# A change to a kernel

A Trainium2 kernel in Tile. Each change is traced through the code before it is run; then its result is given, and at the end why.

## The inputs

From the reference program:

~~~python
D_MODEL = 2048
BATCH = 1
SEQ = 256
DEPTH = 1
MLA_HEADS = 8
QK_NOPE = 128
QK_ROPE = 64
V_HEAD = 128
Q_LORA = 512
KV_LORA = 512
ROPE_THETA = 10000.0
Q_BLOCK = 128
GDN_HEADS = 8
GDN_DK = 128
GDN_DV = 128
CONV_WIDTH = 4
CHUNK = 64
GDN_QK = GDN_HEADS * GDN_DK
GDN_V = GDN_HEADS * GDN_DV
CONV_CH = 2 * GDN_QK + GDN_V
D_FF = ((8 * D_MODEL // 3 + 255) // 256) * 256
EPS = 1e-6
IN_SIZES = (Q_LORA, KV_LORA, QK_ROPE, GDN_QK, GDN_QK, GDN_V, GDN_V, GDN_HEADS, GDN_HEADS, 2 * D_MODEL)
IN_WIDTH = Q_LORA + KV_LORA + QK_ROPE + 2 * GDN_QK + 2 * GDN_V + 2 * GDN_HEADS + 2 * D_MODEL
GRID_W = 64
MIX_WIDTH = D_MODEL
CONV_WIDTH_2 = MIX_WIDTH // 2
NA_HEADS = 16
NA_HEAD_DIM = (MIX_WIDTH - CONV_WIDTH_2) // NA_HEADS
NA_WIDTH = NA_HEADS * NA_HEAD_DIM
CONV_KERNEL = 31
WIN_ROWS_MAX = 8
WIN_COLS = 16
D_FF_2 = 4 * D_MODEL
IN_COLS = 2 * CONV_WIDTH_2 + 3 * NA_WIDTH
RMS_EPS = 1e-6
LN_EPS = 1e-5
NEG_INF = -1e30
_drawn_inputs = setup_inputs
def setup_inputs(seed=0):
    out = dict(first_inputs(seed))
    for name, value in second_inputs(seed + 1).items():
        if name != "x":
            out[name + "_2"] = value
    return out
def setup_inputs(seed=0):
    import zlib
    import numpy as np
    out = dict(_drawn_inputs(seed))
    spreads = {}
    factors = {'b_ada': 4.874,
     'norm_mix': 8.0,
     'norm_ffn': 8.0,
     'q_a_norm': 8.0,
     'kv_a_norm': 8.0,
     'gdn_norm': 8.0,
     'b_dw_2': 4.215,
     'conv_ln_b_2': 7.949,
     'rpb_2': 8.0}
    for name, (base, spread) in spreads.items():
        noise = np.random.default_rng([zlib.crc32(name.encode()), seed]).standard_normal(out[name].shape)
        drawn = base * np.exp(spread * noise) if base else spread * noise
        out[name] = jnp.asarray(drawn.astype(out[name].dtype))
    for name, factor in factors.items():
        out[name] = (out[name] * factor).astype(out[name].dtype)
    return out
~~~

## The kernel

This version passes the check below. Parts that the changes do not touch are left out, as marked.

~~~python
from contextlib import ExitStack
import numpy as np
import concourse.bass as bass
import concourse.tile as tile
from concourse import mybir
F32 = mybir.dt.float32
F32R = mybir.dt.float32r
I32 = mybir.dt.int32
AF = mybir.ActivationFunctionType
ALU = mybir.AluOpType
AX = mybir.AxisListType
P = 128
T = 256
D = 2048
KT = D // P
NH = 8
UNIT = 1024
KGROUPS = ((0, 1), (2, 3), (4, 5, 6, 7), (8, 9, 10, 11), (12, 13, 14, 15))
HGROUPS = (range(0, 16), range(16, 32), range(32, 44))
DFF = 5632
EPS = 1e-6
NEG = -1e30
_VEC = {}
_off = 0
for _n, _w in (("c", 16), ("norm_mix", 16), ("norm_ffn", 16), ("b_ada", 96), ("final_norm", 16),
               ("pre_mix", 16), ("post_mix", 16), ("pre_mlp", 16), ("post_mlp", 16), ("q_a", 4),
               ("kv_a", 4), ("conv_w", 96), ("gdn_norm", 1), ("w_dw", 248), ("b_dw", 8),
               ("ln_g", 8), ("ln_b", 8), ("invf", 1), ("dt", 8), ("alog", 8), ("sel", 1)):
# ... lines 29 to 32 left out
def _const_array():
    i = np.arange(P)
# ... lines 35 to 37 left out
    rot = np.zeros((P, P), np.float32)
# ... lines 39 to 43 left out
    out["causal"] = np.where(c <= s, 0.0, NEG)
# ... lines 45 to 47 left out
    out["lv1t"] = out["lv0"].T
    return np.concatenate([np.asarray(out[n], np.float32) for n in CONSTS], axis=1)
def _blocks(w, order, width=P):
    k, n = w.shape
    t = w.reshape(k // P, P, n // width, width)
    ks = np.array([o[0] for o in order])
    cs = np.array([o[1] for o in order])
    per = UNIT // width
    assert len(order) % per == 0
    t = t[ks, :, cs, :].reshape(len(order) // per, per, P, width)
    return np.ascontiguousarray(t.transpose(0, 2, 1, 3)).reshape(len(order) // per, P, UNIT)
def _cols(v):
    return np.ascontiguousarray(v.reshape(-1, P).T)
def layout(I):
    I = {k: np.asarray(v) for k, v in I.items()}
    A = {}
    A["x"] = np.ascontiguousarray(I["x"][0].T.reshape(KT, P, T))
    A["pos"] = np.ascontiguousarray(np.broadcast_to(I["positions"][0][None, :], (P, T)))
    invf = (np.float32(1.0) / np.power(np.float32(10000.0), np.arange(0, 64, 2, dtype=np.float32) / np.float32(64.0)))
    sel = np.zeros((P, 1), np.float32)
    sel[::32] = 1.0
    vec = {
        "c": _cols(I["c"][0]), "norm_mix": _cols(I["norm_mix"][0]), "norm_ffn": _cols(I["norm_ffn"][0]),
        "b_ada": _cols(I["b_ada"][0]), "final_norm": _cols(I["final_norm"]),
        "pre_mix": _cols(I["pre_mix_g_2"][0]), "post_mix": _cols(I["post_mix_g_2"][0]),
        "pre_mlp": _cols(I["pre_mlp_g_2"][0]), "post_mlp": _cols(I["post_mlp_g_2"][0]),
        "q_a": _cols(I["q_a_norm"][0]), "kv_a": _cols(I["kv_a_norm"][0]),
        "conv_w": I["conv_w"][0].reshape(4, 24, P).transpose(2, 1, 0).reshape(P, 96),
        "gdn_norm": I["gdn_norm"][0].reshape(P, 1),
        "w_dw": I["w_dw_2"][0].reshape(31, 8, P).transpose(2, 1, 0).reshape(P, 248),
        "b_dw": _cols(I["b_dw_2"][0]), "ln_g": _cols(I["conv_ln_g_2"][0]), "ln_b": _cols(I["conv_ln_b_2"][0]),
        "invf": np.tile(invf, 4)[:, None], "dt": np.broadcast_to(I["dt_bias"][0], (P, 8)),
        "alog": np.broadcast_to(I["A_log"][0], (P, 8)), "sel": sel,
    }
    A["vec"] = np.ascontiguousarray(np.concatenate([vec[n] for n in _VEC], axis=1), dtype=np.float32)
    A["const"] = _const_array()
    wa = I["w_ada"][0]
    pairs = []
    for q in range(8):
        pairs += [wa[:, D + 256 * q:D + 256 * q + 256], wa[:, 256 * q:256 * q + 256]]
# ... lines 88 to 102 stand in the diff
        parts += [uq[:, h, 128:], uq[:, h + 1, 128:], uq[:, h, :128], uq[:, h + 1, :128]]
    A["wuq"] = _blocks(np.concatenate(parts, 1), [(k, c) for c in range(12) for k in range(4)])
    ukv = I["w_ukv"][0].reshape(512, 8, 2, 128)
# ... lines 106 to 122 stand in the diff
    inside = (w[None] >= cs[:, None]) & (w[None] < cs[:, None] + 16)
    dr = r[None] - r[:, None] + 7
    dc = np.clip(w[None] - w[:, None], -15, 15) + 15
    bias = np.where(inside, I["rpb_2"][0][:, dr, dc], np.float32(NEG)).astype(np.float32)
    A["bias"] = np.ascontiguousarray(bias.reshape(16, 2, P, T).transpose(0, 2, 1, 3)).reshape(16, P, 2 * T)
    return A
def emit(nc, tc, st, a, tap=None, mark=None):
    V, S, G, PE = nc.vector, nc.scalar, nc.gpsimd, nc.tensor
    tap = tap or (lambda name, t: None)
# ... lines 132 to 147 stand in the diff
    def one(name, shape, dt=F32):
        return sb.tile(list(shape), dt, tag=name, name=name, bufs=1)
    vec = one("vec", (P, NVEC))
    S.dma_start(vec, a["vec"])
    const = one("const", (P, P * len(CONSTS)))
    cn = {n: const[:, P * i:P * i + P] for i, n in enumerate(CONSTS)}
    ident = cn["ident"]
    def vc(name, i=0, n=1):
# ... lines 156 to 161 stand in the diff
        def unit(self):
            raw = tl("raw", (P, UNIT))
            nc.sync.dma_start(raw, self.src[self.u])
            self.u += 1
            return raw
        def next(self):
            if self.i == UNIT:
                raw = self.unit()
                self.hi, self.lo = tl("hi", (P, UNIT), F32R), tl("lo", (P, UNIT), F32R)
# ... lines 171 to 176 stand in the diff
    def proj(out, stream, xs, first=True, last=True):
        n = len(xs)
        for i, (xh, xl) in enumerate(xs):
            wh, wl = stream.next()
# ... lines 181 to 186 stand in the diff
            wh, wl = stream.next()
            for j, out in enumerate(outs):
                sl = slice(P * j, P * j + P)
                PE.matmul(out, xh[:, sl], wh, start=(i == 0), stop=False)
                PE.matmul(out, xh[:, sl], wl, start=False, stop=False)
                PE.matmul(out, xl[:, sl], wh, start=False, stop=(i == n - 1))
    def split(tag, src, scale=None):
        h, l = tl(tag, dt=F32R), tl(tag, dt=F32R)
        if scale is None:
            S.activation(h, src, AF.Copy)
            V.tensor_tensor(l, src, h.bitcast(F32), op=ALU.subtract)
        else:
            S.activation(h, src, AF.Copy, scale=scale)
            V.scalar_tensor_tensor(l, src, scale, h.bitcast(F32), op0=ALU.mult, op1=ALU.subtract)
        return h, l
    def newton(src, n, mul, eps, post=None):
        v, y, t = sm(n), sm(n), sm(n)
        i1 = sm(n, I32)
        V.tensor_scalar(v, src, mul, eps, op0=ALU.mult, op1=ALU.add)
        V.tensor_scalar(i1, v.bitcast(I32), 1, None, op0=ALU.logical_shift_right)
        V.tensor_scalar(y.bitcast(I32), i1, -1, 0x5F3759DF, op0=ALU.mult, op1=ALU.add)
        for _ in range(3):
            V.tensor_tensor(t, y, y, op=ALU.mult)
            V.scalar_tensor_tensor(t, t, -0.5, v, op0=ALU.mult, op1=ALU.mult)
            V.scalar_tensor_tensor(y, t, 1.5, y, op0=ALU.add, op1=ALU.mult)
# ... lines 212 to 232 stand in the diff
    def bcast_sb(r):
        p = ps("ax")
        bcast(p, r)
        t = tl("rb")
        S.activation(t, p, AF.Copy)
        return t
    mv = one("mv", (P, 96))
# ... lines 240 to 248 stand in the diff
            PE.matmul(p[32 * g:32 * g + 32, :], cact[:, k:k + 1].to_broadcast([P, 32]), w[:, o:o + 512],
                      start=(k < 4), stop=(k >= KT - 4), tile_position=(0, 32 * g))
# ... lines 251 to 260 stand in the diff
                V.tensor_scalar(s, w[:, o:o + 512], cact[:, 0:1], None, op0=ALU.mult)
# ... lines 262 to 267 stand in the diff
            PE.matmul(q[:, i:i + 1], s[:, P * i:P * i + P], rhs, start=True, stop=True)
        for i, n in ((0, 2), (2, 2)):
            c = chunks[i]
            V.tensor_tensor(mv[:, c:c + n], q[:, i:i + n], vc("b_ada", c, n), op=ALU.add)
    tc_ = sm(16)
    S.activation(tc_, vc("c", 0, 16), AF.Tanh, scale=0.5)
    V.scalar_tensor_tensor(tc_, tc_, 1.0, vc("c", 0, 16), op0=ALU.add, op1=ALU.mult)
    V.tensor_scalar(cact, tc_, 0.5, None, op0=ALU.mult)
    x = []
    ss = SumSq()
    for k in range(KT):
        t = tl("Y")
        S.dma_start(t, a["x"][k])
        x.append(t)
# ... lines 282 to 288 stand in the diff
        t = tl("ca")
        V.scalar_tensor_tensor(t, src, g, rb, op0=ALU.mult, op1=ALU.mult)
        h, l = tl("H", dt=F32R), tl("H", dt=F32R)
        S.activation(h, t, AF.Identity, bias=mv[:, sh:sh + 1])
        V.scalar_tensor_tensor(l, t, mv[:, sh:sh + 1], h.bitcast(F32), op0=ALU.add, op1=ALU.subtract)
        return h, l
    mark("gates")
# ... lines 296 to 331 stand in the diff
        PE.transpose(pt[:, P * j:P * j + P], misc[:, P * j:P * j + P], ident)
    lg = one("lg", (P, 2, 16))
    V.tensor_copy(lg, pt.rearrange("p (j c) -> p j c", j=2)[:, :, 64:80])
    beta, g, ab, nb, ex, u, ln = [one(n, (P, 2, 8)) for n in ("beta", "g", "ab", "nb", "ex", "u", "ln")]
    S.activation(beta, lg[:, :, 0:8], AF.Tanh, scale=0.5)
    V.tensor_scalar(beta, beta, 0.5, 0.5, op0=ALU.mult, op1=ALU.add)
    V.tensor_tensor(g, lg[:, :, 8:16], vc("dt", 0, 8)[:, None, :].to_broadcast([P, 2, 8]), op=ALU.add)
    V.tensor_scalar(nb, g, -1.0, None, op0=ALU.mult)
    V.tensor_tensor(ab, g, nb, op=ALU.max)
    S.activation(ex, ab, AF.Exp, scale=-1.0)
    V.tensor_scalar(u, ex, 1.0, None, op0=ALU.add)
    S.activation(ln, u, AF.Ln)
    V.scalar_tensor_tensor(nb, u, -1.0, ex, op0=ALU.add, op1=ALU.subtract)
    V.reciprocal(ab, u)
    V.tensor_tensor(nb, nb, ab, op=ALU.mult)
    V.tensor_tensor(ln, ln, nb, op=ALU.subtract)
    V.scalar_tensor_tensor(g, g, 0.0, ln, op0=ALU.max, op1=ALU.add)
    ea = sm(8)
    S.activation(ea, vc("alog", 0, 8), AF.Exp)
    V.tensor_scalar(ea, ea, -1.0, None, op0=ALU.mult)
    V.tensor_tensor(g, g, ea[:, None, :].to_broadcast([P, 2, 8]), op=ALU.mult)
    pg = ps("ax")
    PE.matmul(pg[:, 0:16], cn["tri"], g.rearrange("p j c -> p (j c)"), start=True, stop=True)
    PE.matmul(pg[:, 16:32], cn["blk"], g.rearrange("p j c -> p (j c)"), start=True, stop=True)
    cum, kdf, bef = [one(n, (P, 2, 8)) for n in ("cum", "kdf", "bef")]
    f16 = lambda t: t.rearrange("p j c -> p (j c)")
    V.tensor_copy(f16(cum), pg[:, 0:16])
    V.tensor_tensor(f16(kdf), pg[:, 16:32], f16(cum), op=ALU.subtract)
    S.activation(kdf, kdf, AF.Exp)
    S.activation(bef, cum, AF.Exp)
    V.tensor_tensor(bef, bef, beta, op=ALU.mult)
    hb = one("hb", (P, 2, 8))
    V.tensor_scalar(hb, beta, 0.5, None, op0=ALU.mult)
    tap("beta", beta)
    tap("g", g)
    yb = []
    def conv4(c):
        p = ps("ps")
        proj(p, wq, h)
        up = tl("up", (P, T + 32))
        G.memset(up[:, 0:3], 0.0)
        S.activation(up[:, 3:3 + T], p, AF.Copy)
        y = tl("s2")
        V.tensor_scalar(y, up[:, 0:T], vc("conv_w", 4 * c), None, op0=ALU.mult)
        for i in range(1, 4):
            V.scalar_tensor_tensor(y, up[:, i:i + T], vc("conv_w", 4 * c + i), y, op0=ALU.mult, op1=ALU.add)
        t = tl("th")
        S.activation(t, y, AF.Tanh, scale=0.5)
        V.scalar_tensor_tensor(y, t, 1.0, y, op0=ALU.add, op1=ALU.mult)
        return y
    def tile_pair(p, lhs, rhs):
        for j in range(2):
            sl = slice(P * j, P * j + P)
            PE.matmul(p[:, sl], lhs[:, sl], rhs[:, sl], start=True, stop=True)
    def head(hd):
        mark(f"h{hd}.conv")
# ... lines 388 to 393 stand in the diff
            S.activation(t, s, AF.Square)
            sq.append(t)
        r = newton(tok_sums(sq), 4, 0.25, EPS)
        rs = sm(4)
        V.tensor_scalar(rs[:, 0:2], r[:, 0:2], 0.5 * P ** -0.5, None, op0=ALU.mult)
        V.tensor_scalar(rs[:, 2:4], r[:, 2:4], 0.5, None, op0=ALU.mult)
        qn, kn = tl("qk"), tl("qk")
        for s, d, i in ((q2, qn, 0), (k2, kn, 2)):
            p = ps("ax")
            bcast(p, rs[:, i:i + 2])
            V.tensor_tensor(d, p, s, op=ALU.mult)
        mark(f"h{hd}.dec")
        kbe, kdc, vb = tl("kbe"), tl("kdc"), tl("vb")
        p = ps("ax")
        for j in range(2):
            PE.transpose(p[:, P * j:P * j + P], kn[:, P * j:P * j + P], ident)
        for j in range(2):
            sl = slice(P * j, P * j + P)
            S.activation(kbe[:, sl], p[:, sl], AF.Copy, scale=bef[:, j, hd:hd + 1])
            S.activation(kdc[:, sl], p[:, sl], AF.Copy, scale=kdf[:, j, hd:hd + 1])
        p = ps("ax")
        for j in range(2):
            PE.transpose(p[:, P * j:P * j + P], v2[:, P * j:P * j + P], ident)
        for j in range(2):
            sl = slice(P * j, P * j + P)
            S.activation(vb[:, sl], p[:, sl], AF.Copy, scale=hb[:, j, hd:hd + 1])
        p = ps("ax")
        for j in range(2):
            PE.matmul(p[:, P * j:P * j + P], g[:, j, hd:hd + 1].to_broadcast([P, P]), cn["tri"], start=True, stop=True)
        eg = tl("eG")
        S.activation(eg, p, AF.Exp)
        dT, dL = tl("de"), tl("de")
        for j in range(2):
            sl = slice(P * j, P * j + P)
            V.tensor_scalar(dT[:, sl], p[:, sl], cum[:, j, hd:hd + 1], 0.0, op0=ALU.subtract, op1=ALU.min)
            V.tensor_scalar(dL[:, sl], p[:, sl], cum[:, j, hd:hd + 1], 0.0, op0=ALU.subtract, op1=ALU.max)
        S.activation(dT, dT, AF.Exp)
        S.activation(dL, dL, AF.Exp, scale=-1.0)
        qe = tl("qe")
        G.tensor_tensor(qe, qn, eg, op=ALU.mult)
        b2 = lambda m: m[:, None, :].to_broadcast([P, 2, P])
        v3 = lambda t: t.rearrange("p (j c) -> p j c", j=2)
        G.tensor_tensor(v3(dT), v3(dT), b2(cn["tri"]), op=ALU.mult)
        L, aT = tl("L"), tl("aT")
        p = ps("ax")
        tile_pair(p, kn, kn)
        for j in range(2):
            sl = slice(P * j, P * j + P)
            V.scalar_tensor_tensor(L[:, sl], p[:, sl], beta[:, j, hd:hd + 1], dL[:, sl], op0=ALU.mult, op1=ALU.mult)
        p = ps("ax")
        tile_pair(p, kn, qn)
        V.tensor_tensor(aT, p, dT, op=ALU.mult)
        mark(f"h{hd}.inv")
        Y, Tm, Xm = tl("tx"), tl("tx"), tl("tx")
        p = ps("ax")
        for j in range(2):
            PE.matmul(p[:, P * j:P * j + P], L[:, P * j:P * j + P], ident, start=True, stop=True)
        V.tensor_tensor(v3(Y), v3(p), b2(cn["lv0"]), op=ALU.mult)
        G.tensor_tensor(v3(Tm), b2(ident), v3(Y), op=ALU.subtract)
        G.tensor_tensor(v3(Xm), v3(L), b2(cn["lv1t"]), op=ALU.mult)
        G.tensor_tensor(v3(Xm), b2(ident), v3(Xm), op=ALU.subtract)
        for lv in range(1, 6):
            Y = tl("tx")
            p = ps("ax")
            tile_pair(p, L, Tm)
            V.tensor_tensor(v3(Y), v3(p), b2(cn[f"lv{lv}"]), op=ALU.mult)
            p = ps("ax")
            tile_pair(p, Xm, Y)
            Tn = tl("tx")
            V.tensor_tensor(Tn, Tm, p, op=ALU.subtract)
            if lv < 5:
                p = ps("ax")
                tile_pair(p, Y, Xm)
                Xn = tl("tx")
                V.tensor_tensor(Xn, Xm, p, op=ALU.subtract)
                Xm = Xn
            Tm = Tn
        wT = tl("wT")
        p = ps("ax")
        tile_pair(p, kbe, Tm)
        S.activation(wT, p, AF.Copy, scale=-1.0)
        mark(f"h{hd}.rec")
        O = ps("O")
        vn = tl("vn")
        Sm = None
        for n in range(4):
            j, r0 = n // 2, 64 * (n % 2)
# ... lines 481 to 487 stand in the diff
            S.activation(vn[R, Cj], pv[R, :], AF.Copy)
            if n:
# ... lines 490 to 496 stand in the diff
                    V.tensor_copy(Sn, pS)
                else:
                    V.scalar_tensor_tensor(Sn, Sm, eg[:, 64 * n + 63:64 * n + 64], pS, op0=ALU.mult, op1=ALU.add)
                Sm = Sn
        mark(f"h{hd}.out")
# ... lines 502 to 508 stand in the diff
        V.scalar_tensor_tensor(og, p, 0.5, og, op0=ALU.mult, op1=ALU.mult)
        tap(f"yb{hd}", og)
        yb.append(split("Y", og))
# ... lines 512 to 517 stand in the diff
        ss = SumSq()
        xs = []
        for i in range(4):
            p = ps("ps")
# ... lines 522 to 528 stand in the diff
    S.dma_start(pos, a["pos"])
    ang, nr = tl("ca"), tl("ca")
    V.tensor_copy(ang, pos)
    V.tensor_scalar(ang, ang, vc("invf"), None, op0=ALU.mult)
    V.tensor_scalar(nr, ang, float(np.float32(1.0 / (2 * np.pi))), 12582912.0, op0=ALU.mult, op1=ALU.add)
    V.tensor_scalar(nr, nr, -12582912.0, None, op0=ALU.add)
    rest = 2 * np.pi
    for bits in (6.28125, None, None):
        if bits is None:
            m, e = np.frexp(rest)
            bits = float(np.ldexp(np.round(np.ldexp(m, 11)), e - 11))
        V.scalar_tensor_tensor(ang, nr, -bits, ang, op0=ALU.mult, op1=ALU.add)
        rest -= bits
# ... lines 542 to 548 stand in the diff
    V.tensor_scalar(nr, nr, -1.0, float(np.float32(np.pi / 2)), op0=ALU.mult, op1=ALU.add)
    S.activation(cos, nr, AF.Sin)
    def rope(dst, src, n):
        p = ps("ax")
        PE.matmul(p[:n], cn["rot"][:n, :n], src, start=True, stop=True)
        t = tl("th")
# ... lines 555 to 561 stand in the diff
    V.tensor_copy(kpe[64:128], kpe[0:64])
    mark("mla.v")
    wuv, wuq, wuk = Stream("wuv", 512), Stream("wuq"), Stream("wuk")
    vt = [[tl("H") for _ in range(4)] for _ in range(2)]
    for c in range(2):
        outs = [ps("ps", 512) for _ in range(2)]
        proj_tok(outs, wuv, lat[1])
        for j in range(2):
            for i in range(2):
                S.activation(vt[j][2 * c + i], outs[j][:, T * i:T * i + T], AF.Copy, scale=rlat[1][0][:, j:j + 1])
    ya = []
    sc = 192.0 ** -0.5
    def attend(hd, qn, qp, kn, r0):
        R = slice(r0, r0 + 64)
        pT = [tl("tx"), tl("tx")]
        for qt in range(2):
            n = P * (qt + 1)
            qs = slice(P * qt, P * qt + P)
            p = ps("ax")
            PE.matmul(p[:, :n], qn[:, qs], kn[:, :n], start=True, stop=False)
            PE.matmul(p[:, :n], qp[R, qs], kpe[R, :n], start=False, stop=True, tile_position=(r0, 0))
            s = tl("th")
# ... lines 584 to 589 left out
            S.activation(s[:, :n], s[:, :n], AF.Exp, bias=m, scale=sc, accum_out=z)
            V.reciprocal(z, z)
            V.tensor_scalar(s[:, :n], s[:, :n], z, None, op0=ALU.mult)
            pt = ps("ax")
            for j in range(qt + 1):
# ... lines 595 to 601 stand in the diff
        PE.matmul(o[:, P:], vt[1][hd // 2][:, e], pT[1][:, P:], start=False, stop=True)
        tap(f"ya{hd}", o)
        return split("H", o)
    mark("mla.att")
    for hp in range(4):
        p = ps("ps")
        proj(p, wuq, lat[0])
        t, qp = tl("ca"), tl("qk")
        V.tensor_tensor(t, p, rlat[0][1], op=ALU.mult)
        rope(qp, t, P)
        for i in range(2):
            p = ps("ps")
            proj(p, wuq, lat[0])
            qn = tl("qe")
            V.tensor_tensor(qn, p, rlat[0][1], op=ALU.mult)
            p = ps("ps")
            proj(p, wuk, lat[1])
# ... lines 619 to 635 stand in the diff
        G.tensor_tensor(t, t, t2, op=ALU.add)
        mix.append(split("G", t, 0.5))
    x = []
    for k in range(KT):
        t = tl("Y")
        S.dma_start(t, a["x"][k])
        x.append(t)
    mark("wo")
    ss = SumSq()
    for m in range(16):
        p = ps("ps")
        proj(p, wo, mix)
# ... lines 648 to 654 stand in the diff
    ss = [SumSq(), SumSq()]
# ... lines 656 to 675 stand in the diff
            V.scalar_tensor_tensor(x[m], p, mv[:, 80 + m:81 + m], x[m], op0=ALU.mult, op1=ALU.add)
            if gi == 2:
# ... lines 678 to 684 stand in the diff
    V.tensor_tensor(v2_, pss[:, 2:4], v2_, op=ALU.mult)
    r2 = newton(v2_, 2, 1.0 / D, EPS)
    V.tensor_tensor(r2, r2, r1, op=ALU.mult)
    rb2 = bcast_sb(r2)
    rb1 = bcast_sb(r1)
    r12 = one("r12", (P, 2))
    V.tensor_copy(r12, r2)
# ... lines 692 to 697 stand in the diff
        proj(pa, wag, h2)
        t, s = tl("th"), tl("ca")
        V.tensor_tensor(s, pg, rb2, op=ALU.mult)
        S.activation(t, s, AF.Tanh, scale=0.5)
        s = tl("ca")
        V.tensor_tensor(s, pa, rb2, op=ALU.mult)
        up = tl("up", (P, T + 32))
        G.memset(up[:, 0:15], 0.0)
# ... lines 706 to 742 stand in the diff
        outs = [ps("ps", 512) for _ in range(2)]
        proj_tok(outs, wv2, h2)
        for j in range(2):
# ... lines 746 to 751 stand in the diff
            p = ps("ps")
            proj(p, wqk, h2)
            t = tl(tag)
            V.tensor_tensor(t, p, rb2, op=ALU.mult)
            qk.append(t)
        qf, kf = qk
        o = ps("O")
        for i in range(2):
            hd = 2 * hp + i
            R = slice(64 * i, 64 * i + 64)
            bi = tl("Z", (P, 512))
            S.dma_start(bi, a["bias"][hd])
            pT = [tl("tx"), tl("tx")]
            for qt in range(2):
                qs = slice(P * qt, P * qt + P)
                p = ps("ax")
                PE.matmul(p, qf[R, qs], kf[R, :], start=True, stop=True, tile_position=(64 * i, 0))
                s = tl("th")
                V.scalar_tensor_tensor(s, p, 0.125, bi[:, T * qt:T * qt + T], op0=ALU.mult, op1=ALU.add)
                m, z = sm(1), sm(1)
# ... lines 772 to 778 stand in the diff
                for j in range(2):
                    S.activation(pT[j][:, qs], pt[:, P * j:P * j + P], AF.Copy)
            e = slice((64 * hd) % 256, (64 * hd) % 256 + 64)
            for j in range(2):
# ... lines 783 to 817 stand in the diff
            hid.append(split("G", t))
        for m in range(16):
            p = ps("ps")
            proj(p, wdn2, hid)
            if gi == 0:
                t = tl("Y")
                S.activation(t, p, AF.Copy)
                f.append(t)
            else:
                V.tensor_tensor(f[m], p, f[m], op=ALU.add)
# ... lines 828 to 837 stand in the diff
    rb = bcast_sb(r5)
    for m in range(16):
        V.scalar_tensor_tensor(f[m], f[m], vc("post_mlp", m), rb, op0=ALU.mult, op1=ALU.mult)
        G.tensor_tensor(x[m], x[m], f[m], op=ALU.add)
        nc.sync.dma_start(a["out"][m], x[m])
def kernel(**inputs):
    import concourse.bacc as bacc
    from concourse.bass_utils import run_bass_kernel_spmd
# ... lines 846 to 848 left out
    a["out"] = nc.dram_tensor("out", (KT, P, T), F32, kind="ExternalOutput").ap()
# ... lines 850 to 852 left out
    y = np.asarray(r.results[0]["out"])
    return np.ascontiguousarray(y.reshape(D, T).T).reshape(1, T, D)
~~~

## The check

Each version is built for the chip and then run in the instruction-level simulator with its race detector on. The run must end, and the outputs must be finite and agree with the reference within bounds. A version can fail by a data race, a semaphore race, a deadlock, NaN or inf, wrong values, a read of memory that it has not written, or a refusal by the build. The simulator fills memory that was never written with NaN and refuses most reads of bytes that still belong to an earlier tile. Tile gives a tile its slot at its first write; tiles of one tag take their slots in the order in which the code first writes them, while other ready work may be reordered; a deadlock over slots is found when the kernel is built.

## Change 1, to the kernel above

~~~diff
--- before.py
+++ after.py
@@ -88,15 +88,14 @@
     A["ada0"] = _blocks(np.concatenate(pairs, 1), [(k, q) for q in range(8) for k in range(KT)], 512)
     A["ada1"] = _blocks(wa[:, 2 * D:], [(k, q) for q in range(16) for k in range(KT)], 512)
     wi = I["w_in"][0]
-    wgz = np.concatenate([wi[:, 5200:9296], wi[:, 4160:5184]], 1)
-    A["wgz"] = _blocks(wgz, [(k, c) for g in KGROUPS for c in range(40) for k in g])
+    A["wgz"] = _blocks(wi[:, 5200:9296], [(k, c) for g in KGROUPS for c in range(32) for k in g])
     parts = [wi[:, 1024:1088], wi[:, 5184:5200], np.zeros((D, 48), np.float32)]
     for h in range(NH):
-        for b in (1088, 2112, 3136):
+        for b in (1088, 2112, 3136, 4160):
             parts.append(wi[:, b + 128 * h:b + 128 * h + 128])
     parts += [wi[:, :1024]]
     wq = np.concatenate(parts, 1)
-    A["wq"] = _blocks(wq, [(k, c) for c in range(33) for k in range(KT)])
+    A["wq"] = _blocks(wq, [(k, c) for c in range(41) for k in range(KT)])
     uq = I["w_uq"][0].reshape(512, 8, 192)
     parts = []
     for h in range(0, 8, 2):
@@ -106,17 +105,19 @@
     A["wuk"] = _blocks(ukv[:, :, 0].reshape(512, 1024), [(k, c) for c in range(8) for k in range(4)])
     A["wuv"] = _blocks(ukv[:, :, 1].reshape(512, 1024), [(k, c) for c in range(2) for k in range(4)], 512)
     full = [(k, c) for c in range(16) for k in range(16)]
-    A["woab"] = _blocks(np.concatenate([I["w_o_mla"][0], I["w_o_gdn"][0]], 0), full)
+    A["woab"] = _blocks(np.concatenate([I["w_o_gdn"][0], I["w_o_mla"][0]], 0), full)
     A["wo"] = _blocks(I["w_o"][0], full)
     wgu = I["w_gate_up"][0]
-    A["wgu"] = _blocks(wgu, [(k, c + 44 * u) for c in range(44) for u in range(2) for k in range(KT)])
+    A["wgu"] = _blocks(wgu, [(k, c + 44 * u) for k in range(KT) for c in range(2) for u in range(2)]
+                       + [(k, c + 44 * u) for c in range(2, 44) for u in range(2) for k in range(KT)])
     A["wdn"] = _blocks(I["w_down"][0], [(k, c) for g in HGROUPS for c in range(16) for k in g])
     w2 = I["w_in_2"][0]
     A["wag"] = _blocks(w2[:, :2048], [(k, c + 8 * u) for c in range(8) for u in (1, 0) for k in range(KT)])
     A["wv2"] = _blocks(w2[:, 4096:], [(k, c) for c in range(2) for k in range(KT)], 512)
     A["wqk"] = _blocks(w2[:, 2048:4096], [(k, c + 8 * u) for c in range(8) for u in range(2) for k in range(KT)])
-    A["wo2"] = _blocks(I["w_out_2"][0], full)
-    A["wup"] = _blocks(I["w_up_2"][0], [(k, c) for c in range(64) for k in range(KT)])
+    A["wo2"] = _blocks(I["w_out_2"][0], [(k, c) for g in (range(8, 16), range(8)) for c in range(16) for k in g])
+    A["wup"] = _blocks(I["w_up_2"][0], [(k, c) for k in range(KT) for c in range(4)]
+                       + [(k, c) for c in range(4, 64) for k in range(KT)])
     A["wdn2"] = _blocks(I["w_down_2"][0], [(k, c) for g in range(4) for c in range(16) for k in range(16 * g, 16 * g + 16)])
     r, w = np.arange(T) // 64, np.arange(T) % 64
     cs = np.clip(w - 8, 0, 48)
@@ -132,16 +133,16 @@
     mark = mark or (lambda name: None)
     sb = st.enter_context(tc.tile_pool(name="sb", bufs=1))
     pp = st.enter_context(tc.tile_pool(name="pp", bufs=1, space=bass.MemoryType.PSUM))
-    NB = {"raw": 4, "hi": 3, "lo": 3, "H": 32, "G": 32, "Y": 32, "Z": 4, "up": 3, "th": 3, "s2": 3, "qk": 3,
-          "vb": 1, "kbe": 1, "kdc": 1, "eG": 2, "dd": 1, "de": 3, "L": 1, "aT": 2, "tx": 6, "qe": 2, "wT": 1,
-          "vn": 1, "S": 3, "og": 2, "ca": 3, "rb": 3, "acc": 2, "ada": 1}
+    NB = {"raw": 4, "hi": 3, "lo": 3, "H": 32, "G": 32, "Y": 32, "Z": 2, "up": 3, "th": 3, "s2": 3, "qk": 3, "zz": 2,
+          "vb": 2, "kbe": 2, "kdc": 2, "eG": 2, "de": 3, "L": 2, "aT": 2, "tx": 8, "qe": 2, "wT": 2,
+          "vn": 1, "S": 3, "og": 2, "ca": 3, "rb": 2, "acc": 2, "ada": 1}
     cnt = [0]
     def tl(tag, shape=(P, T), dt=F32, bufs=None):
         cnt[0] += 1
         return sb.tile(list(shape), dt, tag=tag, name=f"{tag}{cnt[0]}", bufs=bufs or NB[tag])
     def sm(n, dt=F32):
         return tl("sm", (P, n), dt, bufs=24)
-    PB = {"ps": 3, "ax": 2, "O": 1, "rec": 2}
+    PB = {"ps": 4, "ax": 3, "O": 1}
     def ps(tag, n=T):
         cnt[0] += 1
         return pp.tile([P, n], F32, tag=tag, name=f"{tag}{cnt[0]}", bufs=PB[tag])
@@ -156,6 +157,24 @@
         return vec[:, _VEC[name][0] + i:_VEC[name][0] + i + n]
     ones = one("ones", (P, P))
     G.memset(ones, 1.0)
+    filler, credit, rate = [], [0.0], [0.0]
+    def pump():
+        credit[0] += rate[0]
+        while credit[0] >= 1.0:
+            credit[0] -= 1.0
+            if not step():
+                credit[0] = 0.0
+    def step():
+        while filler:
+            try:
+                next(filler[0])
+                return True
+            except StopIteration:
+                filler.pop(0)
+        return False
+    def drain():
+        while step():
+            pass
     class Stream:
         def __init__(self, name, width=P):
             self.src, self.w, self.i, self.u = a[name], width, UNIT, 0
@@ -171,6 +190,7 @@
                 S.activation(self.hi, raw, AF.Copy)
                 V.tensor_tensor(self.lo, raw, self.hi.bitcast(F32), op=ALU.subtract)
                 self.i = 0
+                pump()
             sl = slice(self.i, self.i + self.w)
             self.i += self.w
             return self.hi[:, sl], self.lo[:, sl]
@@ -181,6 +201,14 @@
             PE.matmul(out, wh, xh, start=(first and i == 0), stop=False)
             PE.matmul(out, wh, xl, start=False, stop=False)
             PE.matmul(out, wl, xh, start=False, stop=(last and i == n - 1))
+    def proj_wide(outs, stream, xs):
+        n = len(xs)
+        for i, (xh, xl) in enumerate(xs):
+            for out in outs:
+                wh, wl = stream.next()
+                PE.matmul(out, wh, xh, start=(i == 0), stop=False)
+                PE.matmul(out, wh, xl, start=False, stop=False)
+                PE.matmul(out, wl, xh, start=False, stop=(i == n - 1))
     def proj_tok(outs, stream, xs):
         n = len(xs)
         for i, (xh, xl) in enumerate(xs):
@@ -212,21 +240,23 @@
         return y
     class SumSq:
         def __init__(self):
-            self.acc = None
+            self.terms = []
         def add(self, src, scale=1.0):
-            if self.acc is None:
-                self.acc = tl("acc")
-                S.activation(self.acc, src, AF.Square, scale=scale)
-            else:
-                q = tl("th")
-                S.activation(q, src, AF.Square, scale=scale)
-                G.tensor_tensor(self.acc, self.acc, q, op=ALU.add)
-    def tok_sums(accs):
-        p = ps("ax")
-        for i, acc in enumerate(accs):
+            if len(self.terms) == 2:
+                G.tensor_tensor(self.terms[0], self.terms[0], self.terms[1], op=ALU.add)
+                self.terms.pop()
+            q = tl("th" if self.terms else "acc")
+            S.activation(q, src, AF.Square, scale=scale)
+            self.terms.append(q)
+    def tok_sums(sums):
+        p = ps("ax")
+        for i, s in enumerate(sums):
+            terms = s.terms if isinstance(s, SumSq) else [s]
             for j in range(2):
-                PE.matmul(p[:, 2 * i + j:2 * i + j + 1], acc[:, P * j:P * j + P], ones[:, 0:1], start=True, stop=True)
-        return p[:, :2 * len(accs)]
+                for n, t in enumerate(terms):
+                    PE.matmul(p[:, 2 * i + j:2 * i + j + 1], t[:, P * j:P * j + P], ones[:, 0:1],
+                              start=(n == 0), stop=(n == len(terms) - 1))
+        return p[:, :2 * len(sums)]
     def bcast(out, r):
         for j in range(2):
             PE.transpose(out[:, P * j:P * j + P], r[:, j:j + 1].to_broadcast([P, P]), ident)
@@ -240,9 +270,10 @@
     cact = one("cact", (P, 16))
     def ada_pe(stream, chunks):
         p = ps("ps", 512)
-        w = None
         for k in range(KT):
             if k % (UNIT // 512) == 0:
+                if k:
+                    yield
                 w = stream.unit()
             g = k % 4
             o = 512 * (k % (UNIT // 512))
@@ -251,10 +282,13 @@
         s = tl("ada", (P, 512))
         S.activation(s, p, AF.Copy)
         ada_fin(s, chunks, vc("sel"))
+        yield
     def ada_dve(stream, chunks):
         s = tl("ada", (P, 512))
         for k in range(KT):
             if k % (UNIT // 512) == 0:
+                if k:
+                    yield
                 w = stream.unit()
             o = 512 * (k % (UNIT // 512))
             if k == 0:
@@ -262,6 +296,7 @@
             else:
                 V.scalar_tensor_tensor(s, w[:, o:o + 512], cact[:, k:k + 1], s, op0=ALU.mult, op1=ALU.add)
         ada_fin(s, chunks, ones[:, 0:1])
+        yield
     def ada_fin(s, chunks, rhs):
         q = ps("ax")
         for i in range(4):
@@ -282,7 +317,7 @@
         ss.add(t)
         if k == 3:
             S.dma_start(const, a["const"])
-    rb = bcast_sb(newton(tok_sums([ss.acc]), 2, 1.0 / D, EPS))
+    rb = bcast_sb(newton(tok_sums([ss]), 2, 1.0 / D, EPS))
     def modulate(src, rb, norm, sc, sh):
         g = sm(1)
         V.scalar_tensor_tensor(g, mv[:, sc:sc + 1], 1.0, norm, op0=ALU.add, op1=ALU.mult)
@@ -296,36 +331,41 @@
     ada0, wgz = Stream("ada0"), Stream("wgz")
     h = []
     gate = [tl("G") for _ in range(32)]
-    zt = [tl("Z", (P, 512)) for _ in range(4)]
-    acc_to = gate + [zt[i // 2][:, T * (i % 2):T * (i % 2) + T] for i in range(8)]
-    for gi, ks in enumerate(KGROUPS):
+    def ada_group(ks):
         for q in range(ks[0] // 2, (ks[-1] + 1) // 2):
-            ada_pe(ada0, [16 + 2 * q, 17 + 2 * q, 2 * q, 2 * q + 1])
+            yield from ada_pe(ada0, [16 + 2 * q, 17 + 2 * q, 2 * q, 2 * q + 1])
             for k in (2 * q, 2 * q + 1):
                 h.append(modulate(x[k], rb, vc("norm_mix", k), 16 + k, k))
-        for c in range(40):
+    filler.append(ada_group(KGROUPS[0]))
+    for gi, ks in enumerate(KGROUPS):
+        drain()
+        if gi + 1 < len(KGROUPS):
+            nx = KGROUPS[gi + 1]
+            filler.append(ada_group(nx))
+            rate[0] = 4.0 * len(nx) / (4.0 * len(ks))
+        for c in range(32):
             p = ps("ps")
             proj(p, wgz, [h[k] for k in ks])
-            d = acc_to[c]
+            d = gate[c]
             if gi == 0:
                 S.activation(d, p, AF.Copy)
             else:
                 V.tensor_tensor(d, p, d, op=ALU.add)
             if gi == len(KGROUPS) - 1:
-                if c < 32:
-                    S.activation(d, d, AF.Tanh, scale=0.5)
-                else:
-                    t = tl("th")
-                    S.activation(t, d, AF.Tanh, scale=0.5)
-                    V.scalar_tensor_tensor(d, t, 1.0, d, op0=ALU.add, op1=ALU.mult)
-    z2 = acc_to[32:]
+                S.activation(d, d, AF.Tanh, scale=0.5)
+    drain()
+    ada1 = Stream("ada1")
+    for q in range(12):
+        filler.append(ada_dve(ada1, [32 + 4 * q + i for i in range(4)]))
+    rate[0] = 0.25
     for k in range(KT):
         tap(f"h{k}", h[k][0])
     mark("misc")
     wq = Stream("wq")
     pm = ps("ps")
     proj(pm, wq, h)
-    misc = one("misc", (P, T))
+    mz = tl("Z", (P, 512))
+    misc = mz[:, :T]
     S.activation(misc, pm, AF.Copy)
     pt = ps("ax")
     for j in range(2):
@@ -388,6 +428,11 @@
         q2 = conv4(hd)
         k2 = conv4(8 + hd)
         v2 = conv4(16 + hd)
+        p = ps("ps")
+        proj(p, wq, h)
+        t, z2 = tl("th"), tl("zz")
+        S.activation(t, p, AF.Tanh, scale=0.5)
+        V.scalar_tensor_tensor(z2, t, 1.0, p, op0=ALU.add, op1=ALU.mult)
         sq = []
         for s in (q2, k2):
             t = tl("th")
@@ -481,7 +526,7 @@
             R = slice(r0, r0 + 64)
             Cn = slice(64 * n, 64 * n + 64)
             Cj = slice(P * j, P * j + P)
-            pv = ps("rec", P)
+            pv = ps("ax", P)
             PE.matmul(pv[R, :], Tm[R, Cn], vb[R, Cj], start=True, stop=(n == 0), tile_position=(r0, r0))
             if n:
                 PE.matmul(pv[R, :], wT[:, Cn], Sm, start=False, stop=True, tile_position=(0, r0))
@@ -490,7 +535,7 @@
                 PE.matmul(O[:, Cn], Sm, qe[:, Cn], start=True, stop=False)
             PE.matmul(O[:, Cn], vn[R, Cj], aT[R, Cn], start=(n == 0), stop=True, tile_position=(r0, 0))
             if n < 3:
-                pS = ps("rec", P)
+                pS = ps("ax", P)
                 PE.matmul(pS, kdc[R, Cj], vn[R, Cj], start=True, stop=True, tile_position=(r0, 0))
                 Sn = tl("S", (P, P))
                 if n == 0:
@@ -502,7 +547,7 @@
         t = tl("th")
         S.activation(t, O, AF.Square)
         og = tl("og")
-        V.scalar_tensor_tensor(og, O, vc("gdn_norm"), z2[hd], op0=ALU.mult, op1=ALU.mult)
+        V.scalar_tensor_tensor(og, O, vc("gdn_norm"), z2, op0=ALU.mult, op1=ALU.mult)
         r = newton(tok_sums([t]), 2, 1.0 / P, EPS)
         p = ps("ax")
         bcast(p, r)
@@ -512,6 +557,7 @@
     for hd in range(NH):
         head(hd)
     mark("mla.lat")
+    rate[0] = 1.0
     lat = []
     rlat = []
     for nm in ("q_a", "kv_a"):
@@ -522,7 +568,7 @@
             proj(p, wq, h)
             ss.add(p)
             xs.append(split("Y", p, vc(nm, i)))
-        r = newton(tok_sums([ss.acc]), 2, 1.0 / 512, EPS)
+        r = newton(tok_sums([ss]), 2, 1.0 / 512, EPS)
         lat.append(xs)
         rlat.append((r, bcast_sb(r)))
     pos = tl("ca", dt=I32)
@@ -542,7 +588,8 @@
     V.scalar_tensor_tensor(ang, nr, -float(rest), ang, op0=ALU.mult, op1=ALU.add)
     PI = 3.1415925
     V.tensor_scalar(ang, ang, PI, -PI, op0=ALU.min, op1=ALU.max)
-    cos, sin = one("cos", (P, T)), one("sin", (P, T))
+    cs = tl("Z", (P, 512))
+    cos, sin = cs[:, :T], cs[:, T:]
     S.activation(sin, ang, AF.Sin)
     V.tensor_scalar(nr, ang, -1.0, None, op0=ALU.mult)
     V.tensor_tensor(nr, ang, nr, op=ALU.max)
@@ -555,7 +602,7 @@
         V.tensor_tensor(t[:n], p[:n], sin[:n], op=ALU.mult)
         G.tensor_tensor(dst, src, cos[:n], op=ALU.mult)
         G.tensor_tensor(dst, dst, t[:n], op=ALU.add)
-    kpe = one("kpe", (P, T))
+    kpe = mz[:, T:]
     kraw = tl("ca")
     G.tensor_copy(kraw[0:64], misc[0:64])
     rope(kpe[0:64], kraw[0:64], 64)
@@ -595,7 +642,7 @@
                 PE.transpose(pt[:, P * j:P * j + P], s[:, P * j:P * j + P], ident)
             for j in range(qt + 1):
                 S.activation(pT[j][:, qs], pt[:, P * j:P * j + P], AF.Copy)
-        o = ps("rec")
+        o = ps("ax")
         e = slice(P * (hd % 2), P * (hd % 2) + P)
         PE.matmul(o[:, :P], vt[0][hd // 2][:, e], pT[0][:, :P], start=True, stop=True)
         PE.matmul(o[:, P:], vt[0][hd // 2][:, e], pT[0][:, P:], start=True, stop=False)
@@ -619,17 +666,13 @@
             kn = tl("aT")
             V.tensor_tensor(kn, p, rlat[1][1], op=ALU.mult)
             ya.append(attend(2 * hp + i, qn, qp, kn, 64 * i))
-    mark("ada1")
-    ada1 = Stream("ada1")
-    for q in range(12):
-        ada_dve(ada1, [32 + 4 * q + i for i in range(4)])
     mark("woab")
     wab, wo = Stream("woab"), Stream("wo")
     mix = []
     for m in range(16):
         pa, pb = ps("ps"), ps("ps")
+        proj(pb, wab, yb)
         proj(pa, wab, ya)
-        proj(pb, wab, yb)
         t, t2 = tl("ca"), tl("og")
         V.scalar_tensor_tensor(t, gate[m], 1.0, pa, op0=ALU.add, op1=ALU.mult)
         V.scalar_tensor_tensor(t2, gate[16 + m], 1.0, pb, op0=ALU.add, op1=ALU.mult)
@@ -648,7 +691,8 @@
         V.scalar_tensor_tensor(x[m], p, mv[:, 32 + m:33 + m], x[m], op0=ALU.mult, op1=ALU.add)
         ss.add(x[m])
         tap(f"x1_{m}", x[m])
-    rb = bcast_sb(newton(tok_sums([ss.acc]), 2, 1.0 / D, EPS))
+    drain()
+    rb = bcast_sb(newton(tok_sums([ss]), 2, 1.0 / D, EPS))
     h = [modulate(x[k], rb, vc("norm_ffn", k), 64 + k, 48 + k) for k in range(KT)]
     mark("ffn1")
     wgu, wdn = Stream("wgu"), Stream("wdn")
@@ -656,20 +700,27 @@
     fg = one("fg", (P, 16))
     V.tensor_tensor(fg, vc("final_norm", 0, 16), vc("pre_mix", 0, 16), op=ALU.mult)
     h2 = []
+    for q in range(12, 16):
+        filler.append(ada_dve(ada1, [32 + 4 * q + i for i in range(4)]))
+    rate[0] = 0.6
     for gi, ks in enumerate(HGROUPS):
         hid = []
         for c in ks:
-            pg, pu = ps("ps"), ps("ps")
-            proj(pg, wgu, h)
-            proj(pu, wgu, h)
+            if c == 0:
+                first = [ps("ps") for _ in range(4)]
+                proj_wide(first, wgu, h)
+            if c < 2:
+                pg, pu = first[2 * c:2 * c + 2]
+            else:
+                pg, pu = ps("ps"), ps("ps")
+                proj(pg, wgu, h)
+                proj(pu, wgu, h)
             t, s = tl("th"), tl("ca")
             S.activation(t, pg, AF.Tanh, scale=0.5)
             V.scalar_tensor_tensor(s, t, 1.0, pg, op0=ALU.add, op1=ALU.mult)
             V.tensor_tensor(s, s, pu, op=ALU.mult)
             hid.append(split("G", s, 0.5))
-        if gi == 0:
-            for q in range(12, 16):
-                ada_dve(ada1, [32 + 4 * q + i for i in range(4)])
+        drain()
         for m in range(16):
             p = ps("ps")
             proj(p, wdn, hid)
@@ -678,7 +729,7 @@
                 ss[0].add(x[m])
                 ss[1].add(x[m], scale=vc("final_norm", m))
                 h2.append(split("H", x[m], fg[:, m:m + 1]))
-    pss = tok_sums([ss[0].acc, ss[1].acc])
+    pss = tok_sums(ss)
     r1 = newton(pss[:, 0:2], 2, 1.0 / D, EPS)
     v2_ = sm(2)
     V.tensor_tensor(v2_, r1, r1, op=ALU.mult)
@@ -692,6 +743,14 @@
     mark("wag")
     wag, wv2, wqk = Stream("wag"), Stream("wv2", 512), Stream("wqk")
     cv = []
+    def conv31(i, up, y):
+        V.tensor_scalar(y, up[:, 0:T], vc("w_dw", 31 * i), None, op0=ALU.mult)
+        for k in range(1, 31):
+            yield
+            V.scalar_tensor_tensor(y, up[:, k:k + T], vc("w_dw", 31 * i + k), y, op0=ALU.mult, op1=ALU.add)
+        S.activation(y, y, AF.Identity, bias=vc("b_dw", i), scale=0.5)
+        yield
+    rate[0] = 2.8
     for i in range(8):
         pg, pa = ps("ps"), ps("ps")
         proj(pg, wag, h2)
@@ -706,37 +765,8 @@
         G.memset(up[:, 15 + T:30 + T], 0.0)
         V.scalar_tensor_tensor(up[:, 15:15 + T], t, 1.0, s, op0=ALU.add, op1=ALU.mult)
         y = tl("Y")
-        V.tensor_scalar(y, up[:, 0:T], vc("w_dw", 31 * i), None, op0=ALU.mult)
-        for k in range(1, 31):
-            V.scalar_tensor_tensor(y, up[:, k:k + T], vc("w_dw", 31 * i + k), y, op0=ALU.mult, op1=ALU.add)
-        S.activation(y, y, AF.Identity, bias=vc("b_dw", i), scale=0.5)
         cv.append(y)
-    for m in range(16):
-        V.scalar_tensor_tensor(x[m], x[m], vc("final_norm", m), rb1, op0=ALU.mult, op1=ALU.mult)
-        tap(f"x2_{m}", x[m])
-    mark("ln")
-    sumc = tl("acc")
-    G.tensor_tensor(sumc, cv[0], cv[1], op=ALU.add)
-    for i in range(2, 8):
-        G.tensor_tensor(sumc, sumc, cv[i], op=ALU.add)
-    om = one("om", (P, P))
-    G.memset(om, 1.0 / 1024)
-    pmean = ps("ax")
-    PE.matmul(pmean, om, sumc, start=True, stop=True)
-    ss = SumSq()
-    for i in range(8):
-        V.tensor_tensor(cv[i], cv[i], pmean, op=ALU.subtract)
-        ss.add(cv[i])
-    rbl = bcast_sb(newton(tok_sums([ss.acc]), 2, 1.0 / 1024, 1e-5))
-    yy = []
-    for i in range(8):
-        V.scalar_tensor_tensor(cv[i], cv[i], vc("ln_g", i), rbl, op0=ALU.mult, op1=ALU.mult)
-        S.activation(cv[i], cv[i], AF.Identity, bias=vc("ln_b", i))
-        t = tl("th")
-        S.activation(t, cv[i], AF.Tanh, scale=0.5)
-        V.scalar_tensor_tensor(cv[i], t, 1.0, cv[i], op0=ALU.add, op1=ALU.mult)
-        tap(f"yc{i}", cv[i])
-        yy.append(split("G", cv[i], 0.5))
+        filler.append(conv31(i, up, y))
     mark("na.v")
     vn2 = [[tl("Y") for _ in range(4)] for _ in range(2)]
     for c in range(2):
@@ -746,6 +776,7 @@
             for i in range(2):
                 S.activation(vn2[j][2 * c + i], outs[j][:, T * i:T * i + T], AF.Copy, scale=r12[:, j:j + 1])
     mark("na")
+    yy = []
     for hp in range(8):
         qk = []
         for tag in ("qe", "aT"):
@@ -772,7 +803,7 @@
                 V.tensor_reduce(m, s, axis=AX.X, op=ALU.max, negate=True)
                 S.activation(s, s, AF.Exp, bias=m, accum_out=z)
                 V.reciprocal(z, z)
-                V.tensor_scalar(s, s, z, None, op0=ALU.mult)
+                S.activation(s, s, AF.Copy, scale=z)
                 pt = ps("ax")
                 for j in range(2):
                     PE.transpose(pt[:, P * j:P * j + P], s[:, P * j:P * j + P], ident)
@@ -783,35 +814,75 @@
                 PE.matmul(o[R, :], vn2[j][hd // 4][:, e], pT[j], start=(j == 0), stop=(j == 1), tile_position=(0, 64 * i))
         tap(f"yat{hp}", o)
         yy.append(split("G", o))
-    mark("wo2")
+    mark("wo2a")
     wo2 = Stream("wo2")
     mx = []
-    ss = SumSq()
     for m in range(16):
         p = ps("ps")
         proj(p, wo2, yy)
-        t = tl("Y")
+        t = tl("H")
         S.activation(t, p, AF.Copy)
-        ss.add(t)
         mx.append(t)
-    rb = bcast_sb(newton(tok_sums([ss.acc]), 2, 1.0 / D, EPS))
+    drain()
+    rate[0] = 0.0
+    mark("ln")
+    sumc = tl("acc")
+    G.tensor_tensor(sumc, cv[0], cv[1], op=ALU.add)
+    for i in range(2, 8):
+        G.tensor_tensor(sumc, sumc, cv[i], op=ALU.add)
+    om = one("om", (P, P))
+    G.memset(om, 1.0 / 1024)
+    pmean = ps("ax")
+    PE.matmul(pmean, om, sumc, start=True, stop=True)
+    ss = SumSq()
+    for i in range(8):
+        V.tensor_tensor(cv[i], cv[i], pmean, op=ALU.subtract)
+        ss.add(cv[i])
+    rbl = bcast_sb(newton(tok_sums([ss]), 2, 1.0 / 1024, 1e-5))
+    yc = []
+    for i in range(8):
+        V.scalar_tensor_tensor(cv[i], cv[i], vc("ln_g", i), rbl, op0=ALU.mult, op1=ALU.mult)
+        S.activation(cv[i], cv[i], AF.Identity, bias=vc("ln_b", i))
+        t = tl("th")
+        S.activation(t, cv[i], AF.Tanh, scale=0.5)
+        V.scalar_tensor_tensor(cv[i], t, 1.0, cv[i], op0=ALU.add, op1=ALU.mult)
+        tap(f"yc{i}", cv[i])
+        yc.append(split("G", cv[i], 0.5))
+    mark("wo2b")
+    ss = SumSq()
+    for m in range(16):
+        V.scalar_tensor_tensor(x[m], x[m], vc("final_norm", m), rb1, op0=ALU.mult, op1=ALU.mult)
+        tap(f"x2_{m}", x[m])
+        p = ps("ps")
+        proj(p, wo2, yc)
+        V.tensor_tensor(mx[m], p, mx[m], op=ALU.add)
+        ss.add(mx[m])
+    rb = bcast_sb(newton(tok_sums([ss]), 2, 1.0 / D, EPS))
     mark("postmix")
     h, ss = [], SumSq()
     for m in range(16):
         V.scalar_tensor_tensor(mx[m], mx[m], vc("post_mix", m), rb, op0=ALU.mult, op1=ALU.mult)
-        G.tensor_tensor(x[m], x[m], mx[m], op=ALU.add)
+        V.tensor_tensor(x[m], x[m], mx[m], op=ALU.add)
         h.append(split("H", x[m], vc("pre_mlp", m)))
+    for m in range(16):
         ss.add(x[m])
         tap(f"x3_{m}", x[m])
-    r4 = newton(tok_sums([ss.acc]), 2, 1.0 / D, EPS)
     mark("ffn2")
     wup, wdn2 = Stream("wup"), Stream("wdn2")
+    r4 = one("r4", (P, 2))
+    V.tensor_copy(r4, newton(tok_sums([ss]), 2, 1.0 / D, EPS))
     f, ss = [], SumSq()
     for gi in range(4):
         hid = []
         for c in range(16):
-            p = ps("ps")
-            proj(p, wup, h)
+            if gi == 0 and c == 0:
+                first = [ps("ps") for _ in range(4)]
+                proj_wide(first, wup, h)
+            if gi == 0 and c < 4:
+                p = first[c]
+            else:
+                p = ps("ps")
+                proj(p, wup, h)
             t = tl("ca")
             S.activation(t, p, AF.Relu)
             V.tensor_tensor(t, t, t, op=ALU.mult)
@@ -828,10 +899,10 @@
             if gi == 3:
                 ss.add(f[m])
     mark("tail")
-    pss = tok_sums([ss.acc])
     rr, v4 = sm(2), sm(2)
     V.tensor_tensor(rr, r4, r4, op=ALU.mult)
     V.tensor_tensor(v4, rr, rr, op=ALU.mult)
+    pss = tok_sums([ss])
     V.tensor_tensor(v4, pss, v4, op=ALU.mult)
     r5 = newton(v4, 2, 1.0 / D, EPS)
     V.tensor_tensor(r5, r5, rr, op=ALU.mult)
~~~

### Trace

1. The hunks, in order.
 - Layout: z columns move from `wgz` (32 columns left) to `wq` (41). `woab` row halves swap. `wgu` and `wup` open k-major. `wo2` is split as k 8..15, then k 0..7.
 - Pools: Z 4→2, rb 3→2, dd dropped; vb, kbe, kdc, L, wT 1→2, tx 6→8, new zz 2. PSUM is ps 4, ax 3, O 1, no `rec`.
 - New `pump`/`step`/`drain`; `Stream.next` pumps; new `proj_wide`.
 - `SumSq` holds up to two terms; `tok_sums` accumulates them.
 - `ada_pe`, `ada_dve` and conv31 become generators.
 - misc/kpe and cos/sin move into Z tiles.
 - Attention conv taps, ln and wo2b are reordered; mx moves to H; r4 becomes a fixed tile.

2. Does each stream's order match its layout? `wq`: 128 leading columns, 8 heads of 4 blocks, 8 latent blocks: 41. `head` takes q, k, v, then `proj(p, wq, h)` for z. 41·16/8 = 82 units, whole. `wgz` with a group of two: 64 blocks, 8 units. `woab` now has gdn rows at k 0..7, and `proj(pb, wab, yb)` comes first with 8 entries. `wgu` opens per k as (c0,u0),(c0,u1),(c1,u0),(c1,u1); `first[2*c:2*c+2]` picks gate and up of c. `wup` likewise. `wo2` gives k 8..15 to the attention `yy`, then 0..7 to `yc`, as the removed code placed conv first. All agree.

3. PSUM: 4+3+1 = 8 tiles, each at most 512 fp32, one bank. The PSUM page gives 8 banks. It fits exactly.

4. SBUF growth: vb, kbe, kdc, L, wT 5 KiB, tx 2, zz 2 = 9 KiB, plus r4. Gone: Z 4, rb 1, misc/cos/sin/kpe 4 = 9 KiB, and dd if it was ever allocated.
 The total in bytes: tiles through `ada` 199552; sm 24·64 = 1536; vec 619·4, padded 2496; constants, if twelve, 6144; ones and om 1024; mv 384; small ones about 1024. The sum is about 212160 against 208 KiB = 212992. The constant list is left out, but against the passing code only r4 is net growth. It is close, and no overflow shows.

5. Does `pump` recurse or clobber? Fillers call `stream.unit()`, never `next`, so there is no nesting. `self.hi`, `self.lo` and `self.i = 0` are set before `pump()`. Each raw tile is consumed before the following yield. `ada_pe` holds one ps bank over 8 units while proj uses the other three; its matmuls go to its own bank, so the `first_mm` zero region of one group does not reach the other. `w` is assigned at k=0 because 0 % 2 is 0.

6. Are h entries present? `ada_group` appends its two h after ada_pe's last yield. `drain()` at the head of each gi runs that tail. gi=0: h[0], h[1] exist; gi=2: h[4..7]; gi=4: h[12..15]. Closed by that `drain()`.

7. Is mv written before it is read? `mv[:, 32 + m]` in the wo loop stands before the `drain()`. Each ada_dve takes 8 steps, so chunks 32..47 need 32 steps and all twelve need 96. Units: misc and heads 66 at 0.25 give 16; lat 16 at 1.0 gives 32; wuv, wuq, wuk 4+6+4 give 46; woab 64 units bring it past 96. The columns are therefore written before wo. Columns 48..79 precede the norm through `drain()`; columns 80..95 precede the down projection through the drain in gi=0.

8. `SumSq`: add 1 takes acc, add 2 takes th, add 3 folds on G and pops, then takes th. One th stays live per sum. In ffn1's last group two sums hold two of three th, and the next add frees one before it takes one. acc: ss[0] and ss[1] use both; later sumc and the ln sum use two, and wo2b's comes after sumc died. In `tok_sums` each column's group finishes before the next column's start, so clearing the bank's bits harms nothing.

9. Slots of rb with two: q and kv latents are two; rb2 and rb1 are two. `rbl` takes rb2's slot after na, while rb1 lives to wo2b m=15; the wo2b rb follows both deaths. Z: mz and cs live together, two; bi comes after. kpe is written on 0:64 by `rope` and on 64:128 by `V.tensor_copy`, before attend.

10. H in postmix: 16 mx plus up to 32 split tiles against 32 slots. At m, after mx[m]'s last read in `V.tensor_tensor(x[m], x[m], mx[m]...)`, live are 15−m mx and 2m+2 split: 17+m, at m=15 exactly 32. h2 died with wqk. Y in na: x 16, cv 8, vn2 8 = 32. G: yy 16 and yc 16 = 32.

11. Can `up` (three slots) with deferred taps deadlock? Each conv31 needs 31 steps; each i gives 4 pumps at 2.8, 11.2 steps. At i=3 about 33 steps have run, so conv31(0) is done. At i=4 about 44, so up 4 waits for up 1, whose last taps stand later in the code. Those taps need only up 1 and y1, which was first written at step 32: ready work that may go ahead.
 up 6 needs conv31(3); y3's first write is at step 94, while the first vn2 write comes at about step 100. up 7 needs conv31(4); y4 is first written at step 125, after all vn2 (about 123). vn2 needs Y slots, wv2 matmuls and r12, none of which wait on up 7.
 What waits with up 4..7 is t in th and the second s in ca. conv31 takes neither. With t6 and t7 held, na still has one th. pg7 and pa7 are evacuated into s tiles as earlier ups land. No cycle is found.

12. Do all taps come before `sumc`? 248 steps are needed; wag 78, wv2 45, wqk 32 units 90, wo2a 45 reach it, and `drain()` before mark("ln") closes it. Moving the x scaling into wo2b is harmless: x is not read between, and rb1 is still live.

13. Four live ps tiles in `proj_wide`: the fillers then are ada_dve only, which use ax. ax in head rec holds pv or pS with the third spare; `attend` has p, pt, o = 3, and each is evacuated without needing a later ax. No pump happens inside either.

14. New operands: `S.activation(s, s, AF.Copy, scale=z)` has a [P,1] scale, a form the ScalarE page allows. `V.scalar_tensor_tensor(z2, t, 1.0, p...)` has one PSUM input; og reads O in PSUM and z2 in SBUF. GpSimd gets only SBUF operands. These are legal.

15. No fault was met. The riskiest access is the up 4..7 reuse under deferred taps, closed by conv31 using only its own `up` and `y`; next is the exact H fit. The forecast is a pass, with slot deadlock the main residual.

Verdict before the run: it passes the check (chance of passing: 80 in 100).

### Result

The version passed the check.

## Why change 1 passed

A near version was refused by the build:

~~~text
ValueError: Not enough space for pool "sb" with 209.1875 kb per partition, max_allocated=0 in MemoryType.SB. There was 207.8740234375 kb per partition left
  Pool allocated at kernel.py:134
  line 921, in kernel: with tile.TileContext(nc) as tc, ExitStack() as st:
~~~

From that version to this one:

~~~diff
--- before.py
+++ after.py
@@ -136,5 +136,5 @@
     NB = {"raw": 4, "hi": 3, "lo": 3, "H": 32, "G": 32, "Y": 32, "Z": 2, "up": 3, "th": 3, "s2": 3, "qk": 3, "zz": 2,
           "vb": 2, "kbe": 2, "kdc": 2, "eG": 2, "de": 3, "L": 2, "aT": 2, "tx": 8, "qe": 2, "wT": 2,
-          "vn": 2, "S": 3, "og": 2, "ca": 3, "rb": 3, "acc": 2, "ada": 1}
+          "vn": 1, "S": 3, "og": 2, "ca": 3, "rb": 2, "acc": 2, "ada": 1}
     cnt = [0]
     def tl(tag, shape=(P, T), dt=F32, bufs=None):
~~~

It holds on SBUF space. `"vn": 1` and `"rb": 2` keep the sum below what the builder has left. The message puts the near version at 209.1875 kb against 207.8740234375 kb. Its only differing lines raise vn to 2 and rb to 3, two extra tiles of 128 by 256 fp32, 1 KiB per partition each. Without them the pool is 207.1875 KiB = 212160 bytes against 212863, so 703 bytes remain. Either tile alone would have been too much. The rule, that the pool must fit in what is left, comes from the message.

Two rb slots must also suffice. `rb2` is read up to the wqk projections and `rb1` only in wo2b. Because the ln block now stands after the attention heads, `rbl` can take the slot that `rb2` leaves, and the norm tile after wo2b comes after the last read of `rbl`. One vn slot makes a head's recurrence wait for the previous head's reads of it, all of which stand earlier in the code.

The near run shows only the space refusal. How that version would run with more room is not run. The deferred conv31 taps reuse three `up` slots; the build and the simulator accepted that order here, which settles nothing about a chip.

The trace in hindsight. The forecast was right. Step 4 decided it: its 212160 bytes match the message less two tiles. It rested on a guess, "if twelve", for the left-out constants; the message bears the sum out.

Step 4's limit is false: "against 208 KiB = 212992"; 212863 bytes were left, so the margin is 703, not 832.

Step 7 is false in "woab 64 units bring it past 96": 16 columns of 16 blocks, eight to a unit, are 32 units, so about 78 steps have run before wo. Its conclusion stands: columns 32 to 47 need 32 steps, and the pumps of `wo`'s own 32 units at rate 1.0 supply the other 18 of the 96, with `drain()` behind them.

The result settles, for the build and simulator, step 11's doubt about slot deadlock and step 10's exact fit of 32 H slots.

To carry over. When a change trades slot counts in a pool that is almost full, add the tiles in bytes against the space the builder reports as left, and check that each tag cut by a slot has no more tiles live at once than it keeps.
